# A change to a kernel

A Trainium2 kernel in Tile. Each change is traced through the code before it is run; then its result is given, and at the end why.

## The inputs

From the reference program:

~~~python
D_MODEL = 1024
BATCH = 1
SEQ = 512
DEPTH = 2
POOL_GROUPS = 4
POOL_WINDOWS = (2, 4, 8, 16)
POOL_WIDTH = 3 * D_MODEL // 8
POOL_GROUP_DIM = POOL_WIDTH // POOL_GROUPS
CONV_WIDTH = 3 * D_MODEL // 8
HEAD_DIM = 64
DIL_CONFIGS = ((128, 1), (512, 4), (2048, 16))
HEADS_PER_GROUP = 4
ATTN_HEADS = HEADS_PER_GROUP * len(DIL_CONFIGS)
ATTN_WIDTH = ATTN_HEADS * HEAD_DIM
ATTN_OUT_WIDTH = HEADS_PER_GROUP * HEAD_DIM
ROT_DIM = HEAD_DIM // 4
ROPE_THETA = 500000.0
QUERY_BLOCK = 128
N_BRANCHES = 3
IN_SPLITS = (POOL_WIDTH, CONV_WIDTH, CONV_WIDTH, CONV_WIDTH, ATTN_WIDTH, ATTN_WIDTH, ATTN_WIDTH, N_BRANCHES * D_MODEL)
IN_WIDTH = POOL_WIDTH + 3 * CONV_WIDTH + 3 * ATTN_WIDTH + N_BRANCHES * D_MODEL
MEM_LEN = 256
MEM_HEADS = 4
MEM_HEAD_DIM = D_MODEL // 8
MEM_WIDTH = MEM_HEADS * MEM_HEAD_DIM
D_FF = ((8 * D_MODEL // 3 + 127) // 128) * 128
CONV_K = 3
RMS_EPS = 1e-6
GRID_W = 64
CTX_LEN = 256
ROPE_THETA_2 = 10000.0
NORM_EPS = 1e-6
NEG_INF = -1e30
C_V = 64
def setup_inputs(seed=0):
    out = dict(first_inputs(seed))
    for name, value in second_inputs(seed + 1).items():
        if name != "x":
            out[name + "_2"] = value
    return out
def setup_inputs(seed=0):
    import zlib
    import numpy as np
    out = dict(_drawn_inputs(seed))
    spreads = {}
    factors = {'ada_b_2': 5.683,
     'norm_g_2': 3.206,
     'ab_sink_2': 64.0,
     'diff_lambda_2': 8.0,
     'diff_subln_g_2': 8.0,
     'mla_q_norm_g_2': 8.0,
     'mla_kv_norm_g_2': 7.593}
    for name, (base, spread) in spreads.items():
        noise = np.random.default_rng([zlib.crc32(name.encode()), seed]).standard_normal(out[name].shape)
        drawn = base * np.exp(spread * noise) if base else spread * noise
        out[name] = jnp.asarray(drawn.astype(out[name].dtype))
    for name, factor in factors.items():
        out[name] = (out[name] * factor).astype(out[name].dtype)
    return out
~~~

## The kernel

This version passes the check below. Parts that the changes do not touch are left out, as marked.

~~~python
import math
from contextlib import ExitStack
import numpy as np
import concourse.bass as bass
import concourse.tile as tile
from concourse import mybir
from concourse.masks import make_identity
from concourse._compat import with_exitstack
F32 = mybir.dt.float32
R = mybir.dt.float32r
BF = mybir.dt.bfloat16
I32 = mybir.dt.int32
# ... lines 13 to 16 left out
P = 128
S = 512
D = 1024
KC = D // P
DEPTH = 2
NF = 22
# ... lines 23 to 50 left out
    for _ in gen:
        pass
class Net:
    def __init__(self, tc, ctx, I, out):
        self.tc, self.nc, self.I, self.out = tc, tc.nc, I, out
# ... lines 56 to 58 left out
        self.ident = self.const.tile([P, P], F32, name="ident")
# ... lines 60 to 64 left out
    def pool(self, ctx, name, bufs=1, **kw):
        return ctx.enter_context(self.tc.tile_pool(name=name, bufs=bufs, reuse_waits="tile", **kw))
# ... lines 67 to 71 left out
        self.psum_pools(self.ringctx, ps=4)
    def psum(self, tag="ps"):
        pool, n = self.banks[tag]
        return pool.tile([P, 2, 512] if tag in ("ps", "S") else [P, 512], F32, name=tag, bufs=n)
    def copy(self, out, in_, scale=1.0):
        return self.nc.scalar.activation(out, in_, AF.Copy, scale=scale)
    def sub(self, out, a, b):
        return self.nc.vector.tensor_tensor(out, a, b, op=ALU.subtract)
    def split(self, hi, lo, src):
        self.copy(hi, src)
        self.sub(lo, src, f32(hi))
    def split_scaled(self, hi, lo, src, s):
        self.copy(hi, src, scale=s)
        self.nc.vector.scalar_tensor_tensor(lo, src, s, f32(hi), op0=ALU.mult, op1=ALU.subtract)
    def wload(self, src, pool=None):
        n = src.shape[1]
        pool = pool or self.wp
        raw = self.rawp.tile([P, 1024], F32, name="raw")
        hi = pool.tile([P, 1024], R, name="whi")
        lo = pool.tile([P, 1024], R, name="wlo")
        self.nc.sync.dma_start(raw[:, :n], src)
        self.split(hi[:, :n], lo[:, :n], raw[:, :n])
        return hi, lo
    def mm3(self, ps, l, r, first, last):
        mm = self.nc.tensor.matmul
        mm(ps, lhsT=l[0], rhs=r[0], start=first, stop=False)
        mm(ps, lhsT=l[0], rhs=r[1], start=False, stop=False)
        mm(ps, lhsT=l[1], rhs=r[0], start=False, stop=last)
# ... lines 100 to 120 left out
        ps = self.psum("ps" if "ps" in self.banks else "S")
        for kc in range(KC):
# ... lines 123 to 127 left out
    def prenorm(self, x, g, hT, t, shift=None, quick=False):
        h = self.big.tile([P, D], F32, name="big")
        r = self.rstd(x, junk=h.bitcast(BF))
        self.nc.vector.scalar_tensor_tensor(h, x, r, g, op0=ALU.mult, op1=ALU.mult)
        if shift is not None:
            (self.nc.vector if quick else self.nc.gpsimd).tensor_tensor(h, h, shift, op=ALU.add)
        self.to_T(h, hT, t)
    def postnorm(self, x, y, g, psum=False, last=False):
        stt = self.nc.vector.scalar_tensor_tensor
        r = self.rstd(y)
        yg = self.yg.tile([P, D], F32, name="yg")
        if psum and not last:
            stt(yg, y, r, g, op0=ALU.mult, op1=ALU.mult)
            self.nc.gpsimd.tensor_tensor(x, x, yg, op=ALU.add)
            return
        (self.nc.vector if last else self.nc.gpsimd).tensor_tensor(yg, y, g, op=ALU.mult)
        stt(x, yg, r, x, op0=ALU.mult, op1=ALU.add)
    def new_hT(self):
        return (self.hp.tile([P, KC, S], R, name="hThi"), self.hp.tile([P, KC, S], R, name="hTlo"))
    def new_hC(self):
        return (self.hcp.tile([P, KC, 256], R, name="hChi"), self.hcp.tile([P, KC, 256], R, name="hClo"))
    def lead1(self, name, l):
# ... lines 150 to 175 stand in the diff
            self.mm3(ps, (unit[0][:, c : c + w], unit[1][:, c : c + w]), (hT[0][:, kc, :n], hT[1][:, kc, :n]),
                     first and i == 0, last and i == len(kcs) - 1)
    def out_part(self, acts, wsrc, tiles, yps, first, last, epi):
        units = [self.wload(w) for w in wsrc]
# ... lines 180 to 188 left out
    def out_tiles(self, acts, units, tiles, epi):
        for t in tiles:
            ps = self.psum()
            for i, (a, u) in enumerate(zip(acts, units)):
                for hf in range(2):
                    c = slice(hf * 512, hf * 512 + 512)
                    self.mm3(ps[:, hf], self.at(a, t), (u[0][:, c], u[1][:, c]), i == 0, i == len(acts) - 1)
            epi(t, ps.rearrange("p a b -> p (a b)"))
# ... lines 197 to 202 left out
    def spill_x(self, write=True):
        d = self.xd.rearrange("(t p) d -> t p d", p=P)
        for t in range(4):
            if write:
                self.nc.sync.dma_start(d[t], self.x[t])
        self.xctx.close()
        return d if write else self.I["x"].rearrange("(j b) d -> b j d", b=4)
    def open_xc(self):
        self.xcctx = ExitStack()
        pool = self.pool(self.xcctx, "xc", side="right")
        self.xc = [pool.tile([P, D], F32, name=f"xc{t}") for t in range(2)]
# ... lines 214 to 216 left out
        nc, I = self.nc, self.I
# ... lines 218 to 251 left out
    def consts1(self):
        nc, I, c = self.nc, self.I, self.c1
        self.mask0 = c.tile([P, 7 * P], BF, name="mask0")
        self.mask12 = c.tile([P, 2 * P], BF, name="mask12")
        with self.tc.tile_pool(name="masktmp", bufs=1) as tp:
            m = tp.tile([P, 9 * P], F32, name="m")
            nc.sync.dma_start(m, I["mask1"])
            nc.vector.tensor_copy(self.mask0, m[:, : 7 * P])
            nc.vector.tensor_copy(self.mask12, m[:, 7 * P :])
        self.poolc = c.tile([P, 3, 2, 17], F32, name="poolc")
# ... lines 262 to 268 stand in the diff
            for kc in range(nk):
# ... lines 270 to 277 stand in the diff
                if 0 <= i - d < len(items) and items[i - d][d] is not None:
                    items[i - d][d]()
            fill.run(ns)
    def ptile(self):
        self.turn = (self.turn + 1) % 3
        return self.yg.tile([P, D], F32, name="yg") if self.turn == 2 else self.big.tile([P, D], F32, name="big")
# ... lines 284 to 304 left out
        PT = self.ptp.tile([P, 6, P], F32, name="PT")[:, :nk]
# ... lines 306 to 318 left out
        nk = PTs[0].shape[1]
# ... lines 320 to 323 left out
        nc, W = self.nc, self.I["w_qkv"]
        tt = nc.vector.tensor_tensor
        for w, name in enumerate("qk"):
            tok = self.work.tile([P, 4, 384], F32, name="tok")
# ... lines 328 to 351 left out
    def items1(self, p, g, fill, oT):
        mm = self.nc.tensor.matmul
        sh = {}
        out = []
        def item(b, h):
# ... lines 357 to 373 left out
                st["P"], r = self.exps(st["s"], st["nm"], 768)
                self.norm_probs(st["P"], r)
            def tr():
                sh[b, h] = self.probs_T(st["P"], 6)
            def pv():
# ... lines 379 to 385 left out
                if b == 3:
                    self.copy(oT, sh["o"])
            return (qk, soft, tr, pv if h else None)
        return [item(b, h) for b in range(4) for h in range(2)]
    def shifts(self, dst, src, k):
        if k in (1, 2):
# ... lines 392 to 397 stand in the diff
        for k in (1, 2):
            for d, s in self.shifts(c, u, k):
                nc.vector.scalar_tensor_tensor(d, s, w[:, 2 - k : 3 - k], d, op0=ALU.mult, op1=ALU.add)
    def conv_branch(self, l, hT, bT):
        nc, I = self.nc, self.I
# ... lines 403 to 424 stand in the diff
            ps = self.psum("p")
            yield from self.projT_steps(ps, self.wload(I["w_pool"][l, c]), hT)
            new = lambda: self.t2.tile([P, 4, P], F32, name="t2")
            u = new()
            self.copy(u, ps.rearrange("p (b j) -> p b j", b=4))
# ... lines 430 to 436 stand in the diff
                keep.append(nxt)
            t = new()
            pc = self.poolc[:, c]
            for i, s in enumerate(keep[-2:]):
                nc.vector.tensor_tensor(s[:, :, 0:4], s[:, :, 0:4], pc[:, i, 1:17].rearrange("p (b j) -> p b j", b=4), op=ALU.mult)
            nc.vector.scalar_tensor_tensor(t, keep[-2], pc[:, 0, 0:1], u, op0=ALU.mult, op1=ALU.subtract)
# ... lines 443 to 447 left out
        nc, I = self.nc, self.I
# ... lines 449 to 459 left out
    def projT_steps(self, ps, unit, hT):
        for kc in range(KC):
            c = slice(kc * P, (kc + 1) * P)
            self.mm3(ps, (unit[0][:, c], unit[1][:, c]), (hT[0][:, kc], hT[1][:, kc]), kc == 0, kc == KC - 1)
            yield 648
    def mix1(self, l, hT, lead):
        nc, I = self.nc, self.I
        with ExitStack() as ctx:
            cf = ExitStack()
            with ExitStack() as c2:
# ... lines 470 to 490 stand in the diff
                fill.add("pool", self.pool_out(l, pooled, aF))
                self.pipeline(self.items1(0, gs[0], fill, oF[0]) + self.items1(1, gs[1], fill, oF[1]), fill, 5800)
                fill.drain()
            self.open_ring()
            mp = self.pool(ctx, "mT", KC)
            with ExitStack() as c2:
# ... lines 497 to 502 left out
                aT, bT, oT = ([parts(f) for f in F] for F in (aF, bF, oF))
                cf.close()
                self.open_x(back)
                mT = []
                for d in range(KC):
# ... lines 508 to 512 left out
                        th = self.t2.tile([P, 512], F32, name="t2")
# ... lines 514 to 518 left out
                        n = self.t2.tile([P, 512], F32, name="t2")
# ... lines 520 to 523 left out
                    t = mp.tile([P, 2, 512], R, name="mT")
                    self.split_scaled(t[:, 0], t[:, 1], m, 0.5)
                    mT.append((t[:, 0], t[:, 1]))
            self.mem_tiles(l)
# ... lines 528 to 534 stand in the diff
        mp = self.pool(self.mctx, "mem", side="right")
        g = self.gain(self.I["norm_memkv"][l])
        self.mT = (mp.tile([P, KC, 256], R, name="mThi"), mp.tile([P, KC, 256], R, name="mTlo"))
        for t in range(2):
            m = self.yg.tile([P, D], F32, name="yg")
            self.nc.sync.dma_start(m, self.I["mem"][t * P : (t + 1) * P])
            self.prenorm(m, g, self.mT, t)
    def out_full(self, ctx, acts, W, tiles, epi):
        wo = self.pool(ctx, "wo", 3)
        Wo = W.rearrange("(k p) d -> k p d", p=P)
        self.out_tiles(acts, [self.wload(Wo[k], wo if k > 4 else None) for k in range(KC)], tiles, epi)
    def mem1(self, l, hT, lead):
        nc, I = self.nc, self.I
        with ExitStack() as ctx:
# ... lines 549 to 552 left out
            mT = self.mT
# ... lines 554 to 559 left out
            for u in range(4):
                w = self.wload(I["w_mv"][l, u])
                for k in range(2):
                    kc = 2 * u + k
                    for t in range(2):
# ... lines 565 to 570 stand in the diff
            pp = self.pool(ctx, "P", 2)
            units = [self.wload(I["w_mq"][l, h]) for h in range(4)]
            qT = [u4.tile([P, 2, 512], R, name="u4") for _ in range(4)]
            oT = [u4.tile([P, 2, 512], R, name="u4") for _ in range(4)]
            def queries(half):
                cs = slice(half * 256, half * 256 + 256)
# ... lines 577 to 581 left out
            def attend(half):
                Ps = []
                for t in (2 * half, 2 * half + 1):
                    q = slice(t * P, (t + 1) * P)
# ... lines 586 to 588 left out
                        self.mm3(sv[:, h], (qT[h][:, 0, q], qT[h][:, 1, q]), (kT[:, h, 0], kT[:, h, 1]), True, True)
                    Pt = pp.tile([P, 4, 256], F32, name="P")
# ... lines 591 to 598 stand in the diff
                    for k in range(8):
# ... lines 600 to 605 stand in the diff
                        v = slice((h + i) * P, (h + i + 1) * P)
                        for k in range(2):
                            self.mm3(ps[:, i, :256], (V[0][:, k, v], V[1][:, k, v]), (PT[0][:, 2 * (h + i) + k], PT[1][:, 2 * (h + i) + k]), k == 0, k == 1)
                        self.split(oT[h + i][:, 0, cs], oT[h + i][:, 1, cs], ps[:, i, :256])
# ... lines 610 to 625 stand in the diff
        nc = self.nc
        nm = self.sm.tile([P, 4], F32, name="nm4")[:, :group]
        nc.vector.tensor_reduce(nm, sv, axis=AX.X, op=ALU.min)
        if nsink is not None:
# ... lines 630 to 633 left out
        if nsink is not None:
# ... lines 635 to 637 left out
            nc.vector.tensor_tensor(den, den, es, op=ALU.add)
# ... lines 639 to 649 stand in the diff
        with ExitStack() as ctx:
            cp = self.pool(ctx, "cw")
            self.t2 = self.pool(ctx, "t2", 5)
# ... lines 653 to 655 left out
            cw = cp.tile([P, NF, 3], F32, name="cw")
            nc.sync.dma_start(cw, I["conv_ffn_w"][l])
            g = self.gain(I["norm_ffn_post"][l])
# ... lines 659 to 666 stand in the diff
            early = {}
            for n in (4, 4, 4, 3, 3, 4):
                acts = []
                for f in range(f0, f0 + n):
# ... lines 671 to 677 stand in the diff
                        ps = self.psum()
                        for i in range(2):
                            self.projT(ps[:, i], self.wload(I["w_up"][l, i * NF + f]), hT, range(KC), col=P)
                    c = self.t2.tile([P, 4, P], F32, name="t2")
                    self.conv3(c, ps[:, 0].rearrange("p (b j) -> p b j", b=4), cw[:, f])
                    cf = c.rearrange("p b j -> p (b j)")
                    nc.scalar.activation(cf, cf, AF.Silu)
                    a = self.t2.tile([P, 512], F32, name="t2")
# ... lines 686 to 692 left out
                    else:
                        self.split(t[:, 0], t[:, 1], a)
                    acts.append((t[:, 0], t[:, 1]))
                    if f > 1:
                        fill.run(3)
                epi = None
# ... lines 699 to 705 stand in the diff
    def reorder(self):
        nc = self.nc
        d = self.dram.tile([S, D], F32, name="xd")
        for b in range(4):
            nc.sync.dma_start(d[b * P : (b + 1) * P], self.x[b])
        for t in range(4):
            for b in range(4):
                nc.sync.dma_start(self.x[t][32 * b : 32 * b + 32], d[b * P + 32 * t : b * P + 32 * t + 32])
    def ada_setup(self):
        nc, I = self.nc, self.I
        raw = self.const.tile([P, KC, 2], F32, name="craw")
        nc.sync.dma_start(raw[:, :, 0], I["c_2"].rearrange("o (k p) -> p (o k)", p=P))
        nc.sync.dma_start(raw[:, :, 1], I["c_ctx_2"].rearrange("(k p) -> p k", p=P))
        self.cs = self.const.tile([P, KC, 2], F32, name="cs")
        nc.scalar.activation(self.cs, raw, AF.Silu)
        self.ones = self.const.tile([P, 32], F32, name="ones")
        nc.gpsimd.memset(self.ones, 1.0)
        self.ada = [self.dram.tile([2, 6, D], F32, name=f"ada{l}") for l in range(DEPTH)]
    def ada_rows(self, l, pool):
        nc, I = self.nc, self.I
        for i in range(6):
# ... lines 727 to 745 left out
            for q in range(4):
                r, h = q // 2, q % 2
                rows, cols = slice(32 * q, 32 * q + 32), slice(h * 512, h * 512 + 512)
# ... lines 749 to 751 left out
                nc.tensor.matmul(ps[rows], lhsT=self.ones, rhs=acc[r][:, cols], start=True, stop=True, tile_position=(0, 32 * q))
            nc.vector.tensor_tensor(bias, bias, ps, op=ALU.add)
            if gi is not None:
                nc.vector.scalar_tensor_tensor(bias, bias, 1.0 if i in (1, 4) else 0.0, ng, op0=ALU.add, op1=ALU.mult)
            for q in range(4):
# ... lines 757 to 768 stand in the diff
        with self.tc.tile_pool(name="masktmp", bufs=1) as tp:
# ... lines 770 to 808 left out
    def transposed(self, tok, col, tiles, dst, scale, w=P, tag="p"):
        tiles = list(tiles)
# ... lines 811 to 819 left out
    def proj_ab(self, hT, i, g, tags, tiles=(0, 1, 2, 3, 4, 5)):
        tok = self.work.tile([P, 6, 256], F32, name="tok")
        v = self.work.tile([P, 6, P], F32, name="v", bufs=3)
        def evac(t, ps):
            self.copy(tok[:, t], ps[:, 0:256])
            self.nc.vector.tensor_copy(v[:, t], ps[:, 256:384])
            if t < 4:
                for u, nh in ((tok, 4), (v, 2))[: 2 if i == 4 else 1]:
                    self.rope2(u[:, t].rearrange("p (h d) -> p h d", d=64), self.tabs["cos_ab"][:, t], self.tabs["sin_ab"][:, t], nh, 64)
# ... lines 829 to 831 left out
        for n, src, col, s in lst:
# ... lines 833 to 839 left out
        sh = {}
# ... lines 841 to 871 left out
            def tr():
                sh["T", t] = self.probs_T(sh[t][0][0], 6)
# ... lines 874 to 889 left out
            def tr():
                sh["T", t] = self.probs_T(sh[t][0][0], 2)
            return (qk, soft, tr, lambda: finish(t, 2))
        return [item(t, m, t == 0 and m == 0) for t in range(4) for m in range(2)] + [ctx_item(t) for t in (4, 5)]
    def window_items(self, g4, g5, fill, oT):
        nc = self.nc
        mm = nc.tensor.matmul
        sh = {}
# ... lines 898 to 924 left out
                st["P"], r = self.exps(st["s"], st["nm"], nk * P, sink)
                self.norm_probs(st["P"], r)
            def tr():
                sh[t, c, kv] = self.probs_T(st["P"], nk)
# ... lines 929 to 940 left out
        def ctx_item(t, half, kv):
# ... lines 942 to 952 left out
                st["P"] = self.ptile()[:, :512]
                i = 4 * kv + 2 * half
                self.softmax(st["P"].rearrange("p (c k) -> p c k", c=2), st["s"], 2, nsink=self.nsink[:, i : i + 2])
            def tr():
                sh[t, half, kv] = self.probs_T(st["P"], 4).rearrange("p (c k) q -> p k c q", k=2)
# ... lines 958 to 966 left out
            return (qk, soft, tr, pv if kv else None)
        return [item(t, c, kv) for t in range(4) for c in range(4) for kv in range(2)] + [ctx_item(t, half, kv) for t in (4, 5) for half in range(2) for kv in range(2)]
    def mix_ab(self, hT, lead):
        nc, I = self.nc, self.I
        with ExitStack() as ctx:
# ... lines 972 to 994 stand in the diff
                for h in range(4):
                    items += self.diff_items(h, gs[h], fill, oB[h])
                self.pipeline(items, fill, 2900)
                fill.drain()
                oT = self.new_hT() + self.new_hC()
                self.pipeline(self.window_items(gs[4], gs[5], fill, oT), fill, 0)
                for t in range(6):
                    ps = self.psum("p")
                    for h in range(4):
                        nc.tensor.transpose(ps[:, h * P : (h + 1) * P], oB[h][:, t], self.ident)
                    hi, lo = self.at(oT, t)
                    self.split(hi[:, 4:8], lo[:, 4:8], ps.rearrange("p (h q) -> p h q", h=4))
# ... lines 1007 to 1023 stand in the diff
        nt = len(xs)
        tiles = (4, 5, 0, 1, 2, 3)[6 - nt :]
        with ExitStack() as ctx:
# ... lines 1027 to 1029 left out
            gx = gc = None
            yps = {}
            Wd = I["ffn_w2_2"][l].rearrange("(k p) d -> k p d", p=P)
            W = I["ffn_w13_2"]
            f0 = 0
            early, earlyc = {}, {}
            hc = hT[2:]
            for n in parts:
                acts = []
                for f in range(f0, f0 + n):
                    if f == 0:
                        load = [[self.wload(W[l, i * NF + k]) for i in range(2)] for k in range(2)]
                        if nt > 4:
                            for k in range(2):
                                earlyc[k] = self.psum()[:, 0].rearrange("p (i n) -> p i n", i=2)
# ... lines 1045 to 1051 stand in the diff
                    else:
                        ps = self.psum()
                        pc = self.psum()[:, 0].rearrange("p (i n) -> p i n", i=2) if nt > 4 else None
                        for i in range(2):
                            u = self.wload(W[l, i * NF + f])
# ... lines 1057 to 1065 left out
                    a = ap.tile([P, 2, nt * P], R, name="a")
                    self.split(a[:, 0], a[:, 1], s)
                    acts.append((a[:, 0], a[:, 1]))
                epi = None
                if f0 + n == NF:
# ... lines 1071 to 1077 stand in the diff
    def mla_latents(self, hT, lat, kTs):
        nc, I = self.nc, self.I
# ... lines 1080 to 1082 left out
        gk = work.tile([P, 256], F32, name="gk")
        nc.sync.dma_start(gk, I["mla_kv_norm_g_2"].rearrange("e d -> (e d)").partition_broadcast(P))
        qlT = (lat.tile([P, 3, 512], R, name="qlhi"), lat.tile([P, 3, 512], R, name="qllo"))
        klT = (lat.tile([P, 2, 768], R, name="klhi"), lat.tile([P, 2, 768], R, name="kllo"))
        krs = work.tile([P, 6, 96], F32, name="krs")
        nc.gpsimd.memset(krs, 0.0)
        def norm_T(src, n, g, dst, t):
# ... lines 1090 to 1105 stand in the diff
        for t in range(6):
            nc.tensor.transpose(ps[:96, t * P : (t + 1) * P], krs[:, t], self.ident)
        for j in range(2):
            self.split(kTs[j][0][64:96, 0], kTs[j][1][64:96, 0], ps[64:96, :768])
# ... lines 1110 to 1112 left out
    def proj_mla(self, grp, pr, qlT, klT, kT, g, tags):
        nc, I = self.nc, self.I
        if pr == 0:
            tok = g["tok"] = self.work.tile([P, 4, 384], F32, name="tok")
            def evac(t, ps):
                self.copy(tok[:, t], ps)
                self.rope2(tok[:, t].rearrange("p (h d) -> p h d", d=96)[:, :, 64:96], self.tabs["cos_c"][:, t], self.tabs["sin_c"][:, t], 4, 32)
# ... lines 1120 to 1145 left out
    def mla_items(self, grp, pr, kT, g, fill, after, oT):
        sh = {}
        def item(t, h):
# ... lines 1149 to 1163 left out
                st["P"], r = self.exps(st["s"], st["nm"], 768)
                self.norm_probs(st["P"], r)
            def tr():
                sh[t, h] = self.probs_T(st["P"], 6)
            def pv():
# ... lines 1169 to 1173 left out
                if t == 3:
                    self.split(oT[0][:, 2 * grp + pr], oT[1][:, 2 * grp + pr], sh["o"])
            return (qk, soft, tr, pv if h else None)
        return [item(t, h) for t in range(4) for h in range(2)]
    def mix_mla(self, hT, lead):
        nc, I = self.nc, self.I
# ... lines 1180 to 1192 stand in the diff
                    self.psum_pools(c3, S=2, T=2, o=1, p=1)
                    self.work = self.pool(c3, "attn")
                    self.ptp = self.pool(c3, "PT", 3)
                    fill = Fill()
                    gs = [{} for _ in range(4)]
                    keys = [(grp, pr) for grp in range(4) for pr in range(2)]
                    proj = [self.proj_mla(grp, pr, qlT, klT, kTs[pr], gs[grp], ("p",) if grp + pr else ("p", "T", "T")) for grp, pr in keys]
                    drain(proj[0])
                    after = list(zip(keys, proj))[1:] + [None]
                    items = []
                    for (grp, pr), nxt in zip(keys, after):
                        items += self.mla_items(grp, pr, kTs[pr], gs[grp], fill, nxt, oT)
                    self.pipeline(items, fill, 1100)
                    fill.drain()
            self.open_x(back)
            self.open_ring()
            return self.b2_out(ctx, 1, oT, I["mla_w_out_2"][0], self.x, lead)
    def run(self, ctx, stop=None):
# ... lines 1211 to 1213 left out
        self.gp = self.pool(ctx, "gain", 3)
        self.turn = 0
        self.big = self.pool(ctx, "big", 2)
        self.yg = self.pool(ctx, "yg", 1)
        self.jk = self.pool(ctx, "junk")
# ... lines 1219 to 1231 stand in the diff
                    "mem": lambda: self.lead1("norm_ffn_pre", l),
                    "ffn": lambda: self.lead1("norm_mix_pre", l + 1) if l + 1 < DEPTH else self.lead2(0, 0, c=False),
                }
# ... lines 1235 to 1254 stand in the diff
    def dump2(self):
        self.ringctx.close()
# ... lines 1257 to 1289 left out
    col = lambda l, i: w_in[l][:, edges[i] : edges[i + 1]]
    def qkv(l):
        ps = []
# ... lines 1293 to 1357 left out
    tok = 4 * np.arange(4)[None, :] + np.arange(4)[:, None]
# ... lines 1359 to 1368 left out
    I = {k: nc.dram_tensor(f"in_{k}_dram", a.shape, mybir.dt.from_np(a.dtype), kind="ExternalInput").ap() for k, a in arrays.items()}
# ... lines 1370 to 1380 left out
~~~

## The check

Each version is built for the chip and then run in the instruction-level simulator with its race detector on. The run must end, and the outputs must be finite and agree with the reference within bounds. A version can fail by a data race, a semaphore race, a deadlock, NaN or inf, wrong values, a read of memory that it has not written, or a refusal by the build. The simulator fills memory that was never written with NaN and refuses most reads of bytes that still belong to an earlier tile. Tile gives a tile its slot at its first write; tiles of one tag take their slots in the order in which the code first writes them, while other ready work may be reordered; a deadlock over slots is found when the kernel is built.

## Change 1, to the kernel above

~~~diff
--- before.py
+++ after.py
@@ -150,26 +150,27 @@
         g = self.gain(self.I[name][l])
         hT = self.new_hT()
         return hT, lambda t: self.prenorm(self.x[t], g, hT, t)
-    def lead2(self, l, i, c=True):
+    def lead2(self, l, i, c=True, gp=None):
         hT = self.new_hT() + (self.new_hC() if c else ())
         rows = {}
         def pre(t):
             row = int(t > 3)
             if row not in rows:
-                rows[row] = self.mod_row(l, row, i + 1), self.mod_row(l, row, i)
+                rows[row] = [self.mod_row(l, row, i + k, gp if row else None) for k in (1, 0)]
             g, shift = rows[row]
             self.prenorm(self.x[t] if t < 4 else self.xc[t - 4], g, hT, t, shift, quick=t == 3)
         return hT, pre
-    def ending(self, post, pre, tiles):
-        done = []
+    def ending(self, post, pre, lag=1):
         def epi(t, y):
-            if pre and done:
-                pre(done[-1])
+            if len(self.late) > lag:
+                self.late.pop(0)[1]()
             post(t, y)
-            done.append(t)
-            if pre and len(done) == len(tiles):
-                pre(t)
+            if pre:
+                self.late.append((t, lambda: pre(t)))
         return epi
+    def ready(self, t):
+        while any(u == t for u, _ in self.late):
+            self.late.pop(0)[1]()
     def projT(self, ps, unit, hT, kcs, col=0, n=S, w=P, off=0, first=True, last=True):
         for i, kc in enumerate(kcs):
             c = off + i * col
@@ -262,7 +263,9 @@
         nc.sync.dma_start(self.poolc, I["poolc"])
     def tok_proj(self, hT, wsrc, tiles, n, evac, nk=KC, tags=("p",)):
         ws = [self.wload(wsrc[u]) for u in range((nk + 1) // 2)]
+        tiles, todo = list(tiles), None
         for i, t in enumerate(tiles):
+            self.ready(t)
             tag = tags[i % len(tags)]
             ps = (self.psum()[:, 0] if tag == "ps" else self.psum(tag))[:, :n]
             hi, lo = self.at(hT, t)
@@ -270,8 +273,15 @@
                 w, k = ws[kc // 2], kc % 2
                 self.mm3(ps, (hi[:, kc], lo[:, kc]),
                          (w[0][:, k * n : k * n + n], w[1][:, k * n : k * n + n]), kc == 0, kc == nk - 1)
+                if kc == nk // 2 and t != tiles[-1]:
+                    self.ready(tiles[i + 1])
                 yield 1.27 * n
-            evac(t, ps)
+            if todo:
+                todo()
+            r = evac(t, ps)
+            todo = r if callable(r) else None
+        if todo:
+            todo()
     def pipeline(self, items, fill, ns):
         for i in range(len(items) + 3):
             for d in (0, 2, 1, 3):
@@ -392,6 +402,8 @@
             return [(dst[:, k:4, :], src[:, 0 : 4 - k, :]), (dst[:, 0:k, 1:], src[:, 4 - k : 4, : P - 1])]
         j = k // 4
         return [(dst[:, :, j:], src[:, :, : P - j])]
+    def heads(self, u, k):
+        return u[:, 0:k, 0:1] if k in (1, 2) else u[:, :, 0 : k // 4]
     def conv3(self, c, u, w):
         nc = self.nc
         nc.scalar.activation(c, u, AF.Identity, scale=w[:, 2:3])
@@ -403,22 +415,21 @@
         cw = self.work.tile([P, 3, 3], F32, name="cw")
         nc.sync.dma_start(cw, I["conv_b_w"][l])
         four = lambda ap: ap.rearrange("p (b j) -> p b j", b=4)
-        for c in range(3):
-            ts = []
-            for i in range(3):
-                ps = self.psum("p")
-                yield from self.projT_steps(ps, self.wload(I["w_conv"][l, 3 * c + i]), hT)
-                if i < 2:
-                    t = self.t2.tile([P, 512], F32, name="t2")
-                if i == 0:
-                    self.copy(t, ps)
-                    u = t
-                elif i == 1:
-                    nc.vector.tensor_tensor(u, u, ps, op=ALU.mult)
-                    self.conv3(four(t), four(u), cw[:, c])
-                    cv = t
-                else:
-                    nc.vector.tensor_tensor(bT[c], cv, ps, op=ALU.mult)
+        cv = {}
+        for c, i in ((0, 0), (0, 1), (1, 0), (1, 1), (0, 2), (2, 0), (2, 1), (1, 2), (2, 2)):
+            ps = self.psum("p")
+            yield from self.projT_steps(ps, self.wload(I["w_conv"][l, 3 * c + i]), hT)
+            if i < 2:
+                t = self.t2.tile([P, 512], F32, name="t2")
+            if i == 0:
+                self.copy(t, ps)
+                u = t
+            elif i == 1:
+                nc.vector.tensor_tensor(u, u, ps, op=ALU.mult)
+                self.conv3(four(t), four(u), cw[:, c])
+                cv[c] = t
+            else:
+                nc.vector.tensor_tensor(bT[c], cv[c], ps, op=ALU.mult)
     def pool_in(self, l, hT, pooled):
         nc, I = self.nc, self.I
         for c in range(3):
@@ -430,7 +441,7 @@
             cur, keep = u, []
             for i, k in enumerate((1, 2, 4, 8)[: c + 2]):
                 nxt = new()
-                nc.gpsimd.tensor_copy(nxt, cur)
+                nc.gpsimd.tensor_copy(self.heads(nxt, k), self.heads(cur, k))
                 for (d, s), (d0, _) in zip(self.shifts(nxt, cur, k), self.shifts(cur, cur, k)):
                     nc.gpsimd.tensor_tensor(d, d0, s, op=ALU.add)
                 cur = nxt
@@ -470,21 +481,24 @@
                 if l > 0:
                     self.ringctx.close()
                 self.psum_pools(c2, S=2, T=2, o=1, p=1)
-                if hT is None:
+                if l == 0:
                     hT, pre = self.lead1("norm_mix_pre", l)
                     for t in range(4):
                         pre(t)
-                back = self.spill_x(l > 0)
-                fp = self.pool(cf, "brf", 8, side="right")
+                    self.rope1()
+                    self.consts1()
+                    self.ada_setup()
                 self.t2 = self.pool(c2, "t2", 6)
                 self.work = self.pool(c2, "attn")
                 self.qk = self.pool(c2, "qk", 6)
                 self.ptp = self.pool(c2, "PT", 4)
-                oF, aF, bF = ([fp.tile([P, 512], F32, name="brf") for _ in range(n)] for n in (2, 3, 3))
                 fill = Fill()
                 gs = [{}, {}]
                 pooled = []
                 drain(self.proj1(l, 0, hT, gs[0], ("p", "T", "T")))
+                back = self.spill_x(l > 0)
+                fp = self.pool(cf, "brf", 8, side="right")
+                oF, aF, bF = ([fp.tile([P, 512], F32, name="brf") for _ in range(n)] for n in (2, 3, 3))
                 fill.add(1, self.proj1(l, 1, hT, gs[1], ("p",)))
                 fill.add("pool", self.pool_in(l, hT, pooled))
                 fill.add("conv", self.conv_branch(l, hT, bF))
@@ -528,7 +542,7 @@
             g = self.gain(I["norm_mix_post"][l])
             hT, pre = lead()
             post = lambda t, y: self.postnorm(self.x[t], y, g, psum=True, last=t == 3)
-            self.out_full(ctx, mT, I["w_out"][l], range(4), self.ending(post, pre, range(4)))
+            self.out_full(ctx, mT, I["w_out"][l], range(4), self.ending(post, pre))
         return hT
     def mem_tiles(self, l):
         self.mctx = ExitStack()
@@ -565,6 +579,7 @@
                         hi, lo = self.at(mT, t)
                         self.mm3(ps[:, t], (hi[:, kc], lo[:, kc]), (w[0][:, k * 512 : k * 512 + 512], w[1][:, k * 512 : k * 512 + 512]),
                                  kc == 0, kc == KC - 1)
+            self.ready(3)
             self.split(V[0], V[1], ps)
             self.mctx.close()
             mp = self.pool(ctx, "PT")
@@ -591,8 +606,7 @@
                     self.softmax(Pt, sv, 4)
                     Ps.append(Pt)
                 return Ps
-            def values(half, Ps):
-                cs = slice(half * 256, half * 256 + 256)
+            def transposes(Ps):
                 PT = (mp.tile([P, 8, 256], R, name="PThi"), mp.tile([P, 8, 256], R, name="PTlo"))
                 for i, Pt in enumerate(Ps):
                     pt = self.psum()
@@ -600,6 +614,9 @@
                         nc.tensor.transpose(pt[:, k // 4, (k % 4) * P : (k % 4 + 1) * P], Pt[:, k // 2, (k % 2) * P : (k % 2 + 1) * P], self.ident)
                     qh = slice(i * P, (i + 1) * P)
                     self.split(PT[0][:, :, qh], PT[1][:, :, qh], pt.rearrange("p a (k q) -> p (a k) q", q=P))
+                return PT
+            def values(half, PT):
+                cs = slice(half * 256, half * 256 + 256)
                 for h in range(0, 4, 2):
                     ps = self.psum()
                     for i in range(2):
@@ -610,16 +627,19 @@
             queries(0)
             Ps = attend(0)
             queries(1)
-            values(0, Ps)
+            PT = transposes(Ps)
             Ps = attend(1)
+            values(0, PT)
             g = self.gain(I["norm_mem_post"][l])
             hT, pre = lead()
             Wo = I["w_mo"][l].rearrange("(k p) d -> k p d", p=P)
             units = [self.wload(Wo[k]) for k in range(4)]
             acts = [(o[:, 0], o[:, 1]) for o in oT]
-            epi = self.ending(lambda t, y: self.postnorm(self.x[t], y, g, psum=True, last=t == 3), pre, range(4))
-            self.out_tiles(acts, units, (0, 1), epi)
-            values(1, Ps)
+            epi = self.ending(lambda t, y: self.postnorm(self.x[t], y, g, psum=True, last=t == 3), pre)
+            self.out_tiles(acts, units, (0,), epi)
+            PT = transposes(Ps)
+            self.out_tiles(acts, units, (1,), epi)
+            values(1, PT)
             self.out_tiles(acts, units, (2, 3), epi)
         return hT
     def softmax(self, Pt, sv, group, nsink=None):
@@ -639,11 +659,15 @@
         nc.vector.reciprocal(den, den)
         for h in range(group):
             self.norm_probs(Pt[:, h], den[:, h : h + 1])
-    def up_lead(self, nlead, load, pss, hT, cols, extra=None):
-        for cs in cols:
-            for f in range(nlead):
+    def up_lead(self, load, pss, hT):
+        self.ready(1)
+        for half in range(2):
+            cs = slice(half * 256, half * 256 + 256)
+            for f in range(2):
                 for i in range(2):
-                    self.projT(pss[f][:, i, cs], load[f][i], (hT[0][:, :, cs], hT[1][:, :, cs]), range(KC), col=P, n=cs.stop - cs.start)
+                    self.projT(pss[f][:, i, cs], load[f][i], (hT[0][:, :, cs], hT[1][:, :, cs]), range(KC), col=P, n=256)
+                    if f + i:
+                        self.ready(1 + f + i)
     def ffn1(self, l, hT, lead):
         nc, I = self.nc, self.I
         last_layer = l == DEPTH - 1
@@ -659,8 +683,6 @@
             yps = {}
             Wd = I["w_down"][l].rearrange("(k p) d -> k p d", p=P)
             xs = self.x
-            if last_layer:
-                self.reorder()
             fill = Fill()
             fill.add("ada", self.ada_rows(l, ap))
             f0 = 0
@@ -671,7 +693,9 @@
                     if f == 0:
                         load = [[self.wload(I["w_up"][l, i * NF + k]) for i in range(2)] for k in range(2)]
                         early = {k: self.psum() for k in range(2)}
-                        self.up_lead(2, load, early, hT, (slice(0, 256), slice(256, 512)))
+                        self.up_lead(load, early, hT)
+                        if last_layer:
+                            self.reorder()
                     if f in early:
                         ps = early[f]
                     else:
@@ -699,7 +723,7 @@
                 if f0 + n == NF:
                     fill.drain()
                     hT, pre = lead()
-                    epi = self.ending(lambda t, y: self.postnorm(xs[t], y, g, last=t == 3), pre, range(4))
+                    epi = self.ending(lambda t, y: self.postnorm(xs[t], y, g, last=t == 3), pre)
                 self.out_part(acts, [Wd[f] for f in range(f0, f0 + n)], range(4), yps, f0 == 0, f0 + n == NF, epi)
                 f0 += n
         return hT
@@ -757,12 +781,10 @@
                 r, h = q // 2, q % 2
                 nc.sync.dma_start(self.ada[l][r : r + 1, i, h * 512 : h * 512 + 512], bias[32 * q : 32 * q + 1])
             yield 1
-    def mod_row(self, l, row, i):
-        t = self.gp.tile([P, D], F32, name="g")
+    def mod_row(self, l, row, i, pool=None):
+        t = (pool or self.gp).tile([P, D], F32, name="g")
         self.nc.sync.dma_start(t, self.ada[l][row, i].partition_broadcast(P))
         return t
-    def mod_gain(self, l, row, i):
-        return self.mod_row(l, row, i + 1), self.mod_row(l, row, i)
     def consts2(self, c):
         nc, I = self.nc, self.I
         self.mask2 = c.tile([P, 2 * P], BF, name="mask2")
@@ -972,23 +994,27 @@
             with ExitStack() as c2:
                 self.ringctx.close()
                 self.psum_pools(c2, S=2, T=2, o=1, p=1)
-                back = self.spill_x()
                 self.open_xc()
                 hT = hT + self.new_hC()
-                g, sh = self.mod_row(0, 1, 1), self.mod_row(0, 1, 0)
-                for t in (4, 5):
-                    self.prenorm(self.xc[t - 4], g, hT, t, sh)
-                self.xcctx.close()
+                rows = []
+                def pre(t):
+                    if not rows:
+                        rows.extend((self.mod_row(0, 1, 1), self.mod_row(0, 1, 0)))
+                    self.prenorm(self.xc[t - 4], rows[0], hT, t, rows[1])
+                self.late += [(4, lambda: pre(4)), (5, lambda: pre(5))]
                 cp = self.pool(c2, "const2")
                 self.consts2(cp)
                 self.tables(cp, ("cos_ab", "sin_ab"), 64)
                 self.work = self.pool(c2, "attn")
                 self.qk = self.pool(c2, "qk", 5)
-                self.ptp = self.pool(c2, "PT", 4)
-                oB = [cp.tile([P, 6, P], F32, name=f"oB{h}") for h in range(4)]
                 fill = Fill()
                 gs = [{} for _ in range(6)]
                 drain(self.proj_ab(hT, 0, gs[0], ("p", "T", "T")))
+                self.xcctx.close()
+                back = self.spill_x()
+                self.ptp = self.pool(c2, "PT", 4)
+                oBp = self.pool(c2, "oB")
+                oB = [oBp.tile([P, 6, P], F32, name=f"oB{h}") for h in range(4)]
                 for i in range(1, 6):
                     fill.add(i, self.proj_ab(hT, i, gs[i], ("p",)))
                 items = []
@@ -1007,17 +1033,16 @@
             self.open_x(back)
             self.open_xc()
             self.open_ring()
-            self.gp, gp = self.pool(ctx, "gains", 6), self.gp
             hT = self.b2_out(ctx, 0, oT, I["ab_w_out_2"], self.x + self.xc, lead)
-            self.gp = gp
         return hT
     def b2_out(self, ctx, l, oT, W, xs, lead):
         tiles = (4, 5, 0, 1, 2, 3)[6 - len(xs) :]
-        gc = self.mod_row(l, 1, 2) if len(xs) > 4 else None
-        gx = self.mod_row(l, 0, 2)
-        hT, pre = lead()
+        gp = self.pool(ctx, "gains", 4 if len(xs) > 4 else 1)
+        gc = self.mod_row(l, 1, 2, gp) if len(xs) > 4 else None
+        gx = self.mod_row(l, 0, 2, gp)
+        hT, pre = lead(gp)
         post = lambda t, y: self.postnorm(xs[t], y, gx if t < 4 else gc, psum=True, last=t == 3)
-        self.out_full(ctx, [[o[:, k] for o in oT] for k in range(KC)], W, tiles, self.ending(post, pre, tiles))
+        self.out_full(ctx, [[o[:, k] for o in oT] for k in range(KC)], W, tiles, self.ending(post, pre, 2 if len(tiles) > 4 else 1))
         return hT
     def ffn2(self, l, hT, xs, parts, nact, lead):
         nc, I = self.nc, self.I
@@ -1045,7 +1070,7 @@
                                 for i in range(2):
                                     self.projT(earlyc[k][:, i], load[k][i], hc, range(KC), col=P, n=256)
                         early = {k: self.psum() for k in range(2)}
-                        self.up_lead(2, load, early, hT, (slice(0, 256), slice(256, 512)))
+                        self.up_lead(load, early, hT)
                     if f in early:
                         ps = early[f]
                         pc = earlyc.get(f)
@@ -1071,7 +1096,7 @@
                     gc = self.mod_row(l, 1, 5) if nt > 4 else None
                     gx = self.mod_row(l, 0, 5)
                     hT, pre = lead() if lead else (None, None)
-                    epi = self.ending(lambda t, y: self.postnorm(xs[t], y, gx if t < 4 else gc, last=t == 3), pre, tiles)
+                    epi = self.ending(lambda t, y: self.postnorm(xs[t], y, gx if t < 4 else gc, last=t == 3), pre, 2 if nt > 4 else 1)
                 self.out_part(acts, [Wd[f] for f in range(f0, f0 + n)], tiles, yps, f0 == 0, f0 + n == NF, epi)
                 f0 += n
         return hT
@@ -1090,16 +1115,18 @@
             r = self.rstd(src, n)
             tok = work.tile([P, 384], F32, name="lat", bufs=2)[:, :n]
             nc.vector.scalar_tensor_tensor(tok, src, r, g, op0=ALU.mult, op1=ALU.mult)
-            ps = self.psum()[:, 0]
-            for c in range(n // P):
-                nc.tensor.transpose(ps[:, c * P : (c + 1) * P], tok[:, c * P : (c + 1) * P], self.ident)
-            q = slice(t * P, (t + 1) * P)
-            self.split(dst[0][:, :, q], dst[1][:, :, q], ps[:, :n].rearrange("p (c q) -> p c q", c=n // P))
+            def tr():
+                ps = self.psum()[:, 0]
+                for c in range(n // P):
+                    nc.tensor.transpose(ps[:, c * P : (c + 1) * P], tok[:, c * P : (c + 1) * P], self.ident)
+                q = slice(t * P, (t + 1) * P)
+                self.split(dst[0][:, :, q], dst[1][:, :, q], ps[:, :n].rearrange("p (c q) -> p c q", c=n // P))
+            return tr
         def kv_evac(t, ps):
             nc.vector.tensor_copy(krs[:, t, 64:96], ps[:, 256:288])
             if t < 4:
                 self.rope2(krs[:, t : t + 1, 64:96], self.tabs["cos_c"][:, t], self.tabs["sin_c"][:, t], 1, 32)
-            norm_T(ps[:, :256], 256, gk, klT, t)
+            return norm_T(ps[:, :256], 256, gk, klT, t)
         drain(self.tok_proj(hT, I["mla_w_kv_2"], (4, 5, 0, 1, 2, 3), 288, kv_evac, tags=("ps",)))
         drain(self.tok_proj(hT, I["mla_w_q_2"], range(4), 384, lambda t, ps: norm_T(ps, 384, gq, qlT, t), tags=("ps",)))
         ps = self.psum().rearrange("p a b -> p (a b)")
@@ -1180,13 +1207,13 @@
         with ExitStack() as ctx:
             with ExitStack() as c2:
                 self.xcctx.close()
-                back = self.spill_x()
                 lat = self.pool(c2, "lat")
                 self.tables(lat, ("cos_c", "sin_c"), 32)
                 kTs = [(lat.tile([P, 2, 768], R, name=f"kThi{i}"), lat.tile([P, 2, 768], R, name=f"kTlo{i}")) for i in range(2)]
                 with ExitStack() as c3:
                     self.work = self.pool(c3, "latw")
                     qlT, klT = self.mla_latents(hT, lat, kTs)
+                back = self.spill_x()
                 oT = self.new_hT()
                 self.ringctx.close()
                 with ExitStack() as c3:
@@ -1219,13 +1246,11 @@
         self.dram = ctx.enter_context(tc.tile_pool(name="dram", bufs=1, space=bass.MemoryType.DRAM))
         self.xd = self.dram.tile([S, D], F32, name="xd")
         self.open_x(self.I["x"].rearrange("(j b) d -> b j d", b=4))
-        self.ada_setup()
+        self.late = []
         self.hp = self.pool(ctx, "hT")
         hT = None
         with ExitStack() as c:
             self.c1 = self.pool(c, "const1")
-            self.rope1()
-            self.consts1()
             for l in range(DEPTH):
                 leads = {
                     "mix": lambda: self.lead1("norm_mem_pre", l),
@@ -1235,20 +1260,25 @@
                 for n, lead in leads.items():
                     hT = getattr(self, n + "1")(l, hT, lead)
                     if stop == f"{n}{l}":
+                        for _, pre in self.late:
+                            pre()
                         if n == "mix":
                             self.mctx.close()
                         return self.dump1() if (n, l) != ("ffn", 1) else self.dump2()
         self.hcp = self.pool(ctx, "hC")
-        hT = self.mix_ab(hT, lambda: self.lead2(0, 3))
+        hT = self.mix_ab(hT, lambda gp: self.lead2(0, 3, gp=gp))
         if stop == "b2mix0":
+            self.ready(3)
             self.xcctx.close()
             return self.dump2()
         hT = self.ffn2(0, hT, self.x + self.xc, (3, 3, 3, 3, 3, 3, 4), 4, lambda: self.lead2(1, 0))
         if stop == "b2ffn0":
+            self.ready(3)
             self.xcctx.close()
             return self.dump2()
-        hT = self.mix_mla(hT, lambda: self.lead2(1, 3, c=False))
+        hT = self.mix_mla(hT, lambda gp: self.lead2(1, 3, c=False))
         if stop == "b2mix1":
+            self.ready(3)
             return self.dump2()
         self.ffn2(1, hT, self.x, (4, 4, 4, 3, 3, 4), 6, None)
         self.dump2()
~~~

### Trace

1. Hunks in order.
 - `lead2`: row gains are made by `mod_row(..., gp if row else None)`.
 - `ending`/`ready`: prenorms are queued in `self.late`.
 - `tok_proj`: calls `ready`, and an `evac` may return a deferred callable.
 - `heads`: narrows a GpSimd copy in `pool_in`.
 - `conv_branch`: new order of nine units, tag `t2`.
 - `mix1`: constants move in, and spill and `brf` come after the first projection.
 - `mem1`: `ready(3)`; `values` is split into `transposes` and `values`.
 - `up_lead`: calls `ready` between matmul groups.
 - `ffn1`: `reorder` moves after `up_lead`.
 - `mix_ab`/`b2_out`: tiles 4 and 5 are queued, x and xc live longer, `gains` holds 4 or 1.
 - `ffn2`: lag 2. `mla_latents`: transposes are deferred. `mix_mla`: spill moves later. `run`: `late` list and `gp` lambdas.

2. Queue by hand, lag 1, tiles 0..3. epi(0) leaves [0]; epi(1) leaves [0,1]; epi(2) pops 0 and leaves [1,2]; epi(3) pops 1 and leaves [2,3]. With lag 2 and (4,5,0,1,2,3): epi(1) pops 4, epi(2) pops 5, epi(3) pops 0, leaving [1,2,3]. Does the lambda capture the right tile? `t` is a parameter of `epi`, fresh for each call, so it does. A queued `pre` reads `self.x[t]` late, so every queue must empty before x is closed or permuted.

3. Consumers of the queue.
 - `mem1` calls `ready(3)`, which pops 2 and 3, before `queries(0)` reads hT.
 - `up_lead` calls `ready(1)` before columns 0:256. Then f+i = 1, 1, 2 call ready(2), ready(2), ready(3), all before columns 256:512.
 - `reorder` follows `up_lead`, so prenorms 2 and 3 read unpermuted x.
 - In `mix_ab` the queue is [2,3,4,5]. `tok_proj` readies each tile before its matmuls, and `xcctx.close()` and `spill_x()` come after the drain.
 - In `mix_mla` [1,2,3] go in the first `tok_proj` over (4,5,0,1,2,3). Tiles 4 and 5 were popped before xc closed, and the spill follows the latents.
 - `proj1`'s body is left out in part. Its token-major `tok` points to `tok_proj`, and the printed lines show no earlier reader.

4. Gain slots. In `mix_ab`, `gains` has 4: gc, gx and the two row-1 tiles. The pool closes while [1,2,3] are pending, but those read row 0, made with `None`, so they sit in `self.gp`. In `ffn2(0)`, gc and gx take two of three `gp` slots. Row 1 is made at epi(1), after both uses of gc. Row 0 is made at epi(3), after pre(5), the last use of row 1. No circular wait arises. In `mix_ab`, tiles 4 and 5 ask for two gains after post(3) and pre(3) are in the code.

5. PSUM in `ffn2(0)`. The `ps` tag has 4 slots of 2 banks, all 8 banks. `earlyc[0]` and `earlyc[1]` are written first. `ready(1)` takes and frees a third. early[0] takes the third, pre(2) takes and frees the fourth, early[1] takes the fourth. Then `ready(3)` transposes tile 3 into a fifth tile. Does this deadlock? early[0] and early[1] cannot finish: their second halves read hT columns of tile 3. `earlyc[0]` is complete, however, since it depends on hT[2:], and only its later-written readers must run. These can move forward unless they wait on early[0].
 The unit's printed end is a single `s` for x and context columns, `self.split(a[:, 0], a[:, 1], s)`; the lines that fill it are left out. With one `s` the context half needs nothing from early[0].
 The passing code already needed such a forward release. In `mix_ab`, oT and the lead's hT share tag `hThi` with one buffer, and pre(0) was written before the matmuls of tiles 2 and 3 that read oT. A second temporary of one tag for the context half would close the cycle, but no printed line shows one. This remains the main risk.

6. PSUM elsewhere. `mem1` holds one tile for V when `ready(3)` asks for more. `ffn1` holds two early tiles plus the transposes. In the mixers `to_T` takes `S`, since `"ps"` is not in `self.banks` there. All of these have free slots.

7. `pool_in`. k=1: the adds write `[:,1:4,:]` and `[:,0:1,1:]`, leaving `[:,0:1,0:1]`, which `heads` copies. k=2 leaves `[:,0:2,0:1]`, also copied. k=4 leaves `[:,:,0:1]` and k=8 leaves `[:,:,0:2]`, both `0:k//4`. The adds take `d0` and `s` from `cur`, so nothing reads an unwritten part of `nxt`. Each GpSimd core keeps to its own partitions, so the cross-core hazard in the Trainium skill's GPSIMD reference does not arise, and Tile adds the waits anyway.

8. `conv_branch`. At (0,2) cv[0] and cv[1] are live; at (2,1) cv[1], u and the new t. That is at most 4 of 6 `t2` slots. Each (c,1) directly follows (c,0), so `u` is right, and (c,2) reads `cv[c]`.

9. `mem1`. PT has one buffer: transposes of half 0, values(0), then transposes of half 1, in that order. P has two: attend(1) rewrites them after half 0 was transposed. Output tiles 0 and 1 read columns 0:256 from values(0); values(1) precedes tiles 2 and 3.

10. `norm_T`. `tr` for t is emitted before evac(t+1), so `lat` needs one or two of its 2 buffers. The final `todo()` runs the last one before klT or qlT is read elsewhere. A non-callable `evac` result becomes None.

11. Space.
 - `mix1`: x is 16 KiB and `brf` is 8×2 = 16 KiB, so the swap is level.
 - `mix_ab`: x+xc is 24 KiB before; PT 4×3 plus oB 4×3 is 24 KiB after.
 - `mix_mla` latents with x: 16384 + kTs 24576 + ql 12288 + kl 12288 + tables about 1024 + latw 8192 (256 of it for `rope2`) = 74752 B. The old `b2_out` held x 16384 + xc 8192 + gains 24576 + wo 24576 = 73728 B over the same base. `ffn2(0)` holds x+xc 24576, four `a` of 6144 (24576) and, if `yps` keeps six rows of 4096, 24576 more, before its temporaries: at least as much as the latents once one 3072-byte `s` is counted.
 The right-hand stack closes xc before x.

12. Moved constants. `rope1`, `consts1` and `ada_setup` run at l == 0 before `proj1` and before `ada_rows`, which needs `self.ones` and `self.ada`. Their pools stay open outside `c2`. `self.late` is set before the first `tok_proj`.

13. Weighing. No certain fault appears. The riskiest new access is the fifth `ps` request in `ffn2(0)`. It closes if the finished `earlyc[0]` can be read ahead, which the single `s` allows. The forecast is a pass, with a slot deadlock as the leading alternative.

Verdict before the run: it passes the check (chance of passing: 75 in 100).

### Result

The version passed the check.

## Why change 1 passed

A near version read memory that it had not written, or went out of bounds:

~~~text
RuntimeError: Attempt to read data for sbuf tensor hThi_4474 (id: 568) accessed memory that's potentially conflicting with
  - hThi_3476 (line 146, 
~~~

From that version to this one (the hunks that bear on the fault; 12 others are left out):

~~~diff
--- before.py
+++ after.py
@@ -647,10 +661,12 @@
             self.norm_probs(Pt[:, h], den[:, h : h + 1])
     def up_lead(self, load, pss, hT):
+        self.ready(1)
         for half in range(2):
             cs = slice(half * 256, half * 256 + 256)
             for f in range(2):
-                self.ready(2 * half + f)
                 for i in range(2):
                     self.projT(pss[f][:, i, cs], load[f][i], (hT[0][:, :, cs], hT[1][:, :, cs]), range(KC), col=P, n=256)
+                    if f + i:
+                        self.ready(1 + f + i)
     def ffn1(self, l, hT, lead):
         nc, I = self.nc, self.I
~~~

The easiest place to break was `up_lead`. Prenorms are now queued, and its matmuls read `hT[0][:, :, cs]`, two token tiles at a time.

In the passing version `self.ready(1)` runs before columns 0:256. After the (f, i) groups (0,1), (1,0) and (1,1), the code `if f + i: self.ready(1 + f + i)` calls ready(2), ready(2) and ready(3). All of these come before columns 256:512.

The near version called `self.ready(2 * half + f)`. At half 1, f = 0 that is `ready(2)`, yet the matmuls read 256:512, and tile 3's prenorm was still queued. The lags of the near version are not printed. With those of the passing version, `ffn1` enters with [2, 3] and so meets this, and `ffn2` of layer 0 enters with [1, 2, 3], where `ready(0)` finds no entry 0 and pops nothing, so columns of tile 1 are read unwritten as well.

Those bytes in the single-buffer `hThi` still belonged to an earlier tile. That is what the message reports: `hThi_4474` conflicting with `hThi_3476`. The part of the message shown does not name the call; the first read reached is likely the one in `ffn1`.

The deciding rule comes from the code and the check. A queued prenorm is not yet written, and Tile can order a read only after writes already issued. Every tile in a slice must therefore be popped before the slice is read.

On a chip. No chip run of this version is shown, and a pass in the simulator leaves that open.

The trace in hindsight. The forecast was right. Step 3 decided it: it ran the calls ready(1), 2, 2, 3 against the two halves, and step 2's queues [2,3] and [1,2,3] recount correctly.

Step 6 is false in "In the mixers `to_T` takes `S`". In `mix_mla` the latents run before `self.ringctx.close()` with `tags=("ps",)`, so prenorms 1 to 3 use the four-slot `ps` ring there.

Step 5's early release of `earlyc[0]` and step 3's reading of `proj1` rested on left-out lines, as did the `t2` count of step 8, since the fate of the pooled tiles is not printed. The pass settles the slot-deadlock doubt and the space doubt of step 11, whose sums 74752 and 73728 recount correctly.

To carry over. When producers are put in a queue and popped on demand, list for each consumer every tile its slice covers, and check for each possible entry queue that all of them are popped before the first read. A pop keyed on an absent entry does nothing.
